# Down-weight sums merged into fewer vector instructions and respread over the pair loop, with vector, scalar and load-queue order adjusted to match

A Trainium2 kernel in raw Bass, reviewed for correctness before it was run.

## The reference

~~~python
import jax, jax.numpy as jnp
from jax import lax
import numpy as np
D_MODEL = 1024
BATCH = 1
SEQ = 1024
DEPTH = 1
DEC_BATCH = 8
DEC_SEQ = 4
PAST_LEN = 8192
PAGE_SIZE = 128
HEAD_DIM = 64
N_HEADS = 8
D_ATTN = N_HEADS * HEAD_DIM
D_CONV = D_MODEL - D_ATTN
CONV_WIDTH = 3
WINDOWS = (128, 512, 2048)
DILATIONS = (1, 4, 16)
MAX_WINDOW = max(WINDOWS)
Q_BLOCK = 128
D_IN = 3 * D_ATTN + 3 * D_CONV
D_FF = -(-8 * D_MODEL // (3 * 256)) * 256
RMS_EPS = 1e-6
ATTN_SCALE = HEAD_DIM ** -0.5
NEG_INF = -1e30
kernel_name = "hymba_longnet_shortconv_step"
def rms_norm(x, g):
    xf = x.astype(jnp.float32)
    y = xf * lax.rsqrt(jnp.mean(xf * xf, axis=-1, keepdims=True) + RMS_EPS)
    return (y * g.astype(jnp.float32)).astype(x.dtype)
def alibi_slopes():
    return jnp.exp2(-8.0 * jnp.arange(1, N_HEADS + 1, dtype=jnp.float32) / N_HEADS)
def _project(xn, w_in):
    b, t, _ = xn.shape
    z = xn @ w_in
    q, k, v, hc, gb, gc = jnp.split(
        z, [D_ATTN, 2 * D_ATTN, 3 * D_ATTN, 3 * D_ATTN + D_CONV, 3 * D_ATTN + 2 * D_CONV], axis=-1)
    heads = lambda a: a.reshape(b, t, N_HEADS, HEAD_DIM)
    return heads(q), heads(k), heads(v), hc, gb, gc
def _short_conv(u_ext, w_conv, t):
    acc = w_conv[0] * u_ext[:, 0:t]
    for i in range(1, CONV_WIDTH):
        acc = acc + w_conv[i] * u_ext[:, i:i + t]
    return acc
def _dilated_prompt(q, k, v, window, dilation, slopes):
    b, s, h, hd = q.shape
    nk = window // dilation
    n_sub = s // dilation
    nb = -(-n_sub // Q_BLOCK)
    lp = nb * Q_BLOCK
    def classes(a, front):
        a = a.reshape(b, n_sub, dilation, h, hd).transpose(0, 2, 1, 3, 4)
        return jnp.pad(a, ((0, 0), (0, 0), (front, lp - n_sub), (0, 0), (0, 0)))
    qb = classes(q, 0).reshape(b, dilation, nb, Q_BLOCK, h, hd)
    kidx = jnp.arange(nb)[:, None] * Q_BLOCK + jnp.arange(Q_BLOCK + nk)[None, :]
    kb = jnp.take(classes(k, nk), kidx, axis=2)
    vb = jnp.take(classes(v, nk), kidx, axis=2)
    s_qk = jnp.einsum('brnqhd,brnkhd->brnhqk', qb, kb) * ATTN_SCALE
    dist = jnp.arange(Q_BLOCK)[:, None] + nk - jnp.arange(Q_BLOCK + nk)[None, :]
    key_sub = kidx - nk
    valid = (dist >= 0)[None] & (dist <= nk)[None] & (key_sub >= 0)[:, None, :]
    bias = -slopes[:, None, None] * (dilation * dist).astype(jnp.float32)[None]
    s_qk = jnp.where(valid[None, None, :, None], s_qk + bias, NEG_INF)
    m = s_qk.max(-1)
    p = jnp.exp(s_qk - m[..., None])
    l = p.sum(-1)
    o = jnp.einsum('brnhqk,brnkhd->brnqhd', p, vb) / jnp.swapaxes(l, -1, -2)[..., None]
    def back(a):
        a = a.reshape((b, dilation, lp) + a.shape[4:])[:, :, :n_sub]
        return jnp.swapaxes(a, 1, 2).reshape((b, s) + a.shape[3:])
    return back(jnp.swapaxes(m, -1, -2)), back(jnp.swapaxes(l, -1, -2)), back(o)
def _dilated_sample(q, k_all, v_all, n_past, window, dilation, slopes):
    t = q.shape[1]
    nk = window // dilation
    j = jnp.arange(nk + 1)
    idx = n_past + jnp.arange(t)[:, None] - dilation * j[None, :]
    valid = idx >= 0
    idx = jnp.maximum(idx, 0)
    kg = k_all[:, idx]
    vg = v_all[:, idx]
    s_qk = (jnp.einsum('bthd,btjhd->bhtj', q, kg) * ATTN_SCALE
            - slopes[:, None, None] * (dilation * j).astype(jnp.float32))
    s_qk = jnp.where(valid, s_qk, NEG_INF)
    m = s_qk.max(-1)
    p = jnp.exp(s_qk - m[..., None])
    l = p.sum(-1)
    o = jnp.einsum('bhtj,btjhd->bthd', p, vg) / jnp.swapaxes(l, 1, 2)[..., None]
    return jnp.swapaxes(m, 1, 2), jnp.swapaxes(l, 1, 2), o
def _merge_branches(parts):
    m = jnp.stack([p[0] for p in parts])
    l = jnp.stack([p[1] for p in parts])
    o = jnp.stack([p[2] for p in parts])
    w = l * jnp.exp(m - m.max(0, keepdims=True))
    return (w[..., None] * o).sum(0) / w.sum(0)[..., None]
def _finish(x, attn_o, conv_o, w_out, norm_ffn_g, w_gate, w_up, w_down):
    b, t, _ = x.shape
    mix = jnp.concatenate([attn_o.reshape(b, t, D_ATTN).astype(x.dtype), conv_o], axis=-1)
    h = x + mix @ w_out
    hn = rms_norm(h, norm_ffn_g)
    return h + (jax.nn.silu(hn @ w_gate) * (hn @ w_up)) @ w_down
def _layer_prompt(x, norm_mix_g, w_in, w_conv, w_out, norm_ffn_g, w_gate, w_up, w_down):
    t = x.shape[1]
    xn = rms_norm(x, norm_mix_g)
    q, k, v, hc, gb, gc = _project(xn, w_in)
    slopes = alibi_slopes()
    qf, kf, vf = q.astype(jnp.float32), k.astype(jnp.float32), v.astype(jnp.float32)
    parts = [_dilated_prompt(qf, kf, vf, w, d, slopes) for w, d in zip(WINDOWS, DILATIONS)]
    attn_o = _merge_branches(parts)
    u = gc * hc
    u_ext = jnp.pad(u, ((0, 0), (CONV_WIDTH - 1, 0), (0, 0)))
    conv_o = gb * _short_conv(u_ext, w_conv, t)
    y = _finish(x, attn_o, conv_o, w_out, norm_ffn_g, w_gate, w_up, w_down)
    keep = min(MAX_WINDOW, t)
    return y, k[:, t - keep:], v[:, t - keep:], u_ext[:, -(CONV_WIDTH - 1):]
def _layer_sample(x, k_buf, v_buf, conv_buf, norm_mix_g, w_in, w_conv, w_out,
                  norm_ffn_g, w_gate, w_up, w_down):
    t = x.shape[1]
    xn = rms_norm(x, norm_mix_g)
    q, k, v, hc, gb, gc = _project(xn, w_in)
    slopes = alibi_slopes()
    n_past = k_buf.shape[1]
    k_all = jnp.concatenate([k_buf.astype(k.dtype), k], axis=1).astype(jnp.float32)
    v_all = jnp.concatenate([v_buf.astype(v.dtype), v], axis=1).astype(jnp.float32)
    qf = q.astype(jnp.float32)
    parts = [_dilated_sample(qf, k_all, v_all, n_past, w, d, slopes)
             for w, d in zip(WINDOWS, DILATIONS)]
    attn_o = _merge_branches(parts)
    u = gc * hc
    u_ext = jnp.concatenate([conv_buf.astype(u.dtype), u], axis=1)
    conv_o = gb * _short_conv(u_ext, w_conv, t)
    y = _finish(x, attn_o, conv_o, w_out, norm_ffn_g, w_gate, w_up, w_down)
    return y, k, v, u_ext[:, -(CONV_WIDTH - 1):]
def setup_inputs(seed: int = 0) -> dict:
    key = jax.random.key(seed)
    ks = jax.random.split(key, 16)
    f32 = jnp.float32
    n_buf = min(MAX_WINDOW, PAST_LEN)
    def nrm(k, shape, scale):
        return jax.random.normal(k, shape, f32) * scale
    return {
        'x_prompt': nrm(ks[0], (BATCH, SEQ, D_MODEL), 1.0),
        'x_sample': nrm(ks[1], (DEC_BATCH, DEC_SEQ, D_MODEL), 1.0),
        'state_attn_k': nrm(ks[2], (DEPTH, DEC_BATCH, n_buf, N_HEADS, HEAD_DIM), 1.0),
        'state_attn_v': nrm(ks[3], (DEPTH, DEC_BATCH, n_buf, N_HEADS, HEAD_DIM), 1.0),
        'state_conv': nrm(ks[4], (DEPTH, DEC_BATCH, CONV_WIDTH - 1, D_CONV), 1.0),
        'norm_mix_g': 1.0 + nrm(ks[5], (DEPTH, D_MODEL), 0.01),
        'w_in': nrm(ks[6], (DEPTH, D_MODEL, D_IN), D_MODEL ** -0.5),
        'w_conv': nrm(ks[7], (DEPTH, CONV_WIDTH, D_CONV), CONV_WIDTH ** -0.5),
        'w_out': nrm(ks[8], (DEPTH, D_ATTN + D_CONV, D_MODEL), (D_ATTN + D_CONV) ** -0.5),
        'norm_ffn_g': 1.0 + nrm(ks[9], (DEPTH, D_MODEL), 0.01),
        'w_gate': nrm(ks[10], (DEPTH, D_MODEL, D_FF), D_MODEL ** -0.5),
        'w_up': nrm(ks[11], (DEPTH, D_MODEL, D_FF), D_MODEL ** -0.5),
        'w_down': nrm(ks[12], (DEPTH, D_FF, D_MODEL), D_FF ** -0.5),
        'norm_final_g': 1.0 + nrm(ks[13], (D_MODEL,), 0.01),
    }
def reference(x_prompt, x_sample, state_attn_k, state_attn_v, state_conv, norm_mix_g, w_in,
              w_conv, w_out, norm_ffn_g, w_gate, w_up, w_down, norm_final_g):
    yp, ys = x_prompt, x_sample
    kp_l, vp_l, cp_l, ks_l, vs_l, cs_l = [], [], [], [], [], []
    for layer in range(DEPTH):
        yp, kp, vp, cp = _layer_prompt(yp, norm_mix_g[layer], w_in[layer], w_conv[layer],
                                       w_out[layer], norm_ffn_g[layer], w_gate[layer],
                                       w_up[layer], w_down[layer])
        ys, ks, vs, cs = _layer_sample(ys, state_attn_k[layer], state_attn_v[layer],
                                       state_conv[layer], norm_mix_g[layer], w_in[layer],
                                       w_conv[layer], w_out[layer], norm_ffn_g[layer],
                                       w_gate[layer], w_up[layer], w_down[layer])
        kp_l.append(kp); vp_l.append(vp); cp_l.append(cp)
        ks_l.append(ks); vs_l.append(vs); cs_l.append(cs)
    y_prompt = rms_norm(yp, norm_final_g)
    y_sample = rms_norm(ys, norm_final_g)
    new_k_prompt = jnp.stack(kp_l)
    new_v_prompt = jnp.stack(vp_l)
    new_conv_prompt = jnp.stack(cp_l)
    new_k_sample = jnp.stack(ks_l)
    new_v_sample = jnp.stack(vs_l)
    new_conv_sample = jnp.stack(cs_l)
    return (y_prompt, y_sample, new_k_prompt, new_v_prompt, new_conv_prompt,
            new_k_sample, new_v_sample, new_conv_sample)
_drawn_inputs = setup_inputs
def setup_inputs(seed=0):
    import zlib
    import numpy as np
    out = dict(_drawn_inputs(seed))
    spreads = {}
    factors = {'norm_mix_g': 3.827,
     'norm_ffn_g': 39.864,
     'norm_final_g': 30.028,
     'state_attn_k': 2.942,
     'state_attn_v': 3.572}
    for name, (base, spread) in spreads.items():
        noise = np.random.default_rng([zlib.crc32(name.encode()), seed]).standard_normal(out[name].shape)
        drawn = base * np.exp(spread * noise) if base else spread * noise
        out[name] = __import__('jax').numpy.asarray(drawn.astype(out[name].dtype))
    for name, factor in factors.items():
        out[name] = (out[name] * factor).astype(out[name].dtype)
    return out
~~~

## The kernel before

This version passed the check below.

Parts that the change does not touch are left out, as marked.

~~~python
from contextlib import ExitStack
import numpy as np
import concourse.bass as bass
from concourse import mybir
F32 = mybir.dt.float32
F32R = mybir.dt.float32r
I32 = mybir.dt.int32
I16 = mybir.dt.int16
ALU = mybir.AluOpType
ACT = mybir.ActivationFunctionType
AX = mybir.AxisListType
P = 128
D = 1024
KT = D // P
PROMPT = 1024
NB, NT = 8, 4
SAMP = NB * NT
TOK = PROMPT + SAMP
NC = 3
CH = TOK // NC
HEADS, HD = 8, 64
DA = HEADS * HD
PAST = 2048
FF = 2816
EPS = 1e-6
LN2, LN3 = float(np.log(2.0)), float(np.log(3.0))
MASKED = -1e30
FT = FF // P
HK = FT // 2
HT = TOK // 2
QC = TOK // 4
SLOPE = [2.0 ** -(h + 1) for h in range(HEADS)]
FAR = 1536
KEYS = 4 * FAR // 16 + PAST - FAR
KBLK = KEYS // P
ROW = KEYS + SAMP
HALF = ROW // 2
QK_UNITS, V_UNITS, CONV_UNITS, OUT_UNITS = 8, 4, 12, 8
# ... lines 39 to 41 left out
RING = 3
STAGE = 2
SLOTS = 2 * RING
RAWS = 4
PAIR_FIRST, PAIR_END = 4, 20
PAIRS = list(range(PAIR_FIRST, PAIR_END, 2))
QK_JOBS = QK_UNITS * NC
VT = PROMPT // P + 1
V_JOBS = 2 * VT
CONV_JOBS = CONV_UNITS * NC
IN_JOBS = QK_JOBS + V_JOBS + CONV_JOBS
def f32(ap):
    return ap.bitcast(F32)
def build(nc, xT, w, gains, taps, conv_state, state_k, state_v, yT, kT, v_out, conv_tail):
    with ExitStack() as ctx:
        def sb(name, shape, dt=F32):
            return ctx.enter_context(nc.sbuf_tensor(name, shape, dt))
        def sem(name):
            return ctx.enter_context(nc.semaphore(name))
        with nc.sbuf_tensor("qk_place", [P, KT * TOK], F32R) as qk_place:
# ... lines 62 to 69 left out
        with nc.sbuf_tensor("late", [P, 2, KT, TOK], F32) as late:
            pass
        with nc.sbuf_tensor("combo", [P, 2, 4, 4 * HT], F32R) as combo:
# ... lines 73 to 75 left out
        with nc.sbuf_tensor("early", [P, 2, 4, TOK], F32) as early:
            pass
        with nc.sbuf_tensor("combo_b", [P, 2, 2, 4 * HT], F32R) as combo_b:
# ... lines 79 to 84 left out
        with ExitStack() as ffn:
            def over(name, shape, dt=F32):
                return ffn.enter_context(nc.sbuf_tensor(name, shape, dt))
            with nc.sbuf_tensor("third", [P, 8 * HT], F32) as third:
                pass
            combo_c = over("combo_c", [P, 2, 4 * HT], F32R)
            with nc.sbuf_tensor("norms", [P, 3, 4, HT], F32) as norms:
# ... lines 92 to 96 left out
        with nc.sbuf_tensor("v_buf", [P, 2, 2048], F32) as v_buf:
# ... lines 98 to 128 left out
        MOVING = {"P1": A11, "P2": A12, "P3": S4, "P4": A22, "P5": S1, "P6": S2, "P7": S3}
# ... lines 130 to 169 left out
        down_raw = [raw2[:, 0:512], raw2[:, 512:1024], t1, t2, w_stage[:, 0, 0:512], w_stage[:, 0, 512:1024],
                    w_stage[:, 1, 0:512], w_stage[:, 1, 512:1024]]
        sums_buf = norm_row[:, 0:2048]
        y_last = place(("a", 4), 4).rearrange("p (k t) -> p k t", k=KT)
        sq_half = [place(("e", 0)), place(("e", 1))]
# ... lines 175 to 226 left out
        ps = ctx.enter_context(nc.psum_tensor("ps", [P, 8, 512], F32))
        qk_d = nc.dram_tensor("qk_d", [QK_UNITS, 2, P, PROMPT], F32).ap()
        h_d = nc.dram_tensor("h_d", [2, P, FT, HT], F32).ap()
        t_d = nc.dram_tensor("t_d", [HK, P, 2048], F32).ap()
        res_d = nc.dram_tensor("res_d", [P, KT, TOK], F32).ap()
# ... lines 232 to 279 left out
        t_made, gate1, gate2, up2, hidden1, hidden2, dve_lo = (
            sem(n) for n in ("t_made", "gate1", "gate2", "up2", "hidden1", "hidden2", "dve_lo"))
        w_sums, act_sums, down_low, down_put = sem("w_sums"), sem("act_sums"), sem("down_low"), sem("down_put")
        last_ss = sem("last_ss")
        sub_done, sub_put = sem("sub_done"), sem("sub_put")
# ... lines 285 to 307 left out
        def half_unit(f, product):
            if f == 0:
                return raw("gate" if product == "G" else "up", f)
            if product[0] == "A":
                return {"1": raw("gate", f)[:, 512:1024], "2": resid[:, 7360:7872], "3": resid[:, 7872:8384],
                        "4": raw("gate", f + 1)[:, 768:1024]}[product[1]]
            g, u = raw("gate", f), raw("up", f)
            first_t, second_t = weight_t(f)
            return {"P1": g[:, 0:512], "P2": g[:, 512:1024], "P6": second_t, "P7": u[:, 0:512], "P5": first_t,
# ... lines 317 to 379 left out
        def _(sp):
# ... lines 381 to 435 left out
            for i in range(V_JOBS):
# ... lines 437 to 441 left out
                if i == 1:
                    unit(CONV0 + 2)
                if vb and tt in SCORES_BEHIND:
                    for m in SCORES_BEHIND[tt]:
                        load_keys(m + 2)
# ... lines 447 to 532 left out
            sp.wait_ge(y_out, 16)
            def load_raw(what, f):
                at, no = RAW_AT[what, f], RAW_NO[what, f]
                if no == 1 and at < STAGE:
                    sp.wait_ge(w_split, 2 * (FFN0 - STAGE + at) + 2)
                elif no > 1:
# ... lines 539 to 541 left out
                sp.dma_start(raws[at], w[FFN0 + LOAD[what, f]]).then_inc(raw_in[at], 16)
            def store_hidden(h, f):
                sp.wait_ge((hidden1, hidden2)[h], f + 1)
                if f >= 2:
                    sp.wait_ge(h_out[h][f % 2], 16 * (f // 2))
                sp.dma_start(h_d[h, :, f, :].rearrange("p (x t) -> p x t", x=2), b2_of(f) if h else b1[f % 2]
                             ).then_inc(h_out[h][f % 2], 16)
            def load_sums(k):
                if k:
                    sp.wait_ge(scratch_out, 16 * (KT + k))
                else:
                    sp.wait_ge(dve_lo, FIRST_PARTS + 4)
                for x in range(2):
                    sp.dma_start(sums_buf[:, 1024 * x:1024 * x + 1024], w[DOWN0 + HK * x + k]).then_inc(sums_in, 16)
            def store_sums(k):
                sp.wait_ge(w_sums, 4 * k + 4)
                sp.dma_start(t_d[k], sums_buf).then_inc(scratch_out, 16)
            def put_away(k):
                sp.dma_start(res_d[:, k, :], res[:, k, :]).then_inc(scratch_out, 16)
            def load_hidden(name, piece):
                i, j = int(name[1]) - 1, int(name[2]) - 1
                k, n = 4 * piece, 3 if piece == 2 else 4
                f = HK * j + k
                sp.dma_start(place(HOME[name][k], n).rearrange("p (k t) -> p k t", k=n),
                             h_d[i, :, f:f + n, :]).then_inc(part_in_a[name][piece], 16)
            def load_down(n):
                s = STEP_ORDER[n]
                i, k = divmod(s, HK)
                if n >= DOWN_RAWS:
                    low_ready(sp, STEP_ORDER[n - DOWN_RAWS], 0)
                product = DOWN_PRODUCTS[i]
# ... lines 573 to 578 left out
            for f in range(2):
                load_raw("gate", f)
                load_raw("up", f)
            load_raw("gate", 2)
            store_hidden(0, 0)
            store_hidden(1, 0)
            sp.wait_ge(y_done, 2 * KT)
            put_away(0)
            put_away(1)
            load_raw("up", 2)
            load_raw("gate", 3)
            store_hidden(1, 1)
            put_away(2)
            put_away(3)
            load_raw("up", 3)
            put_away(4)
            put_away(5)
            store_hidden(0, 1)
            load_raw("gate", 4)
            put_away(6)
            put_away(7)
            store_hidden(0, 2)
            store_hidden(1, 2)
            load_raw("up", 4)
            sp.wait_ge(scratch_out, 16 * KT)
            load_raw("gate", 5)
            load_raw("up", 5)
            for a in PAIRS:
                n = a + 2
                sums, done = DOWN_SUMS[a], DOWN_SUMS.get(a - 2, ())
                store_hidden(0, a - 1)
                store_hidden(1, a - 1)
                if len(done) > 1:
                    store_sums(done[1])
                    load_sums(sums[0])
                load_raw(*(("gate", n) if n < PAIR_END else ("up", n)))
                if a == PAIR_FIRST:
                    load_sums(0)
                load_raw(*(("up", n) if n < PAIR_END else ("gate", n)))
                if a > PAIR_FIRST:
                    store_sums(sums[0])
                    load_sums(sums[0] + 1)
                if n < PAIR_END:
                    load_raw("gate", n + 1)
                load_raw("up", n + 1)
                if a == PAIR_FIRST:
                    store_sums(0)
                    load_sums(1)
                store_hidden(0, a)
                store_hidden(1, a)
            store_hidden(0, PAIR_END - 1)
            store_hidden(1, PAIR_END - 1)
            load_raw("gate", FT - 1)
            store_sums(HK - 1)
            sp.wait_ge(sub_done, SUBS * len(PAIRS))
            split_ready(sp, (PAIR_END - 1, "P3"))
            for k in range(KT):
                sp.dma_start(res[:, k, :], res_d[:, k, :]).then_inc(x_in[k], 16)
            store_hidden(0, FT - 2)
            store_hidden(1, FT - 2)
            sp.wait_ge(scratch_out, 16 * (KT + HK))
            split_ready(sp, (FT - 2, "P3"))
            split_ready(sp, (FT - 2, "P7"))
# ... lines 642 to 688 left out
        def _(pool):
# ... lines 690 to 742 left out
            for u in range(3, OUT0):
                straight(u)
                if u >= CONV0 + 5 and (u - CONV0 - 5) % 3 == 0:
                    conv_low((u - CONV0 - 5) // 3)
            def spread_reciprocals(t):
# ... lines 748 to 793 left out
            def weight_sums(f):
                g, u = raw("gate", f), raw("up", f)
                raw_ready(pool, "gate", f)
                raw_ready(pool, "up", f)
                if f == PAIR_END:
                    split_ready(pool, (f - 2, "P5"))
                    pool.wait_ge(t_made, T_BASE[f])
# ... lines 801 to 817 left out
            def third_sum(f):
                u = raw("up", f)
                pool.wait_ge(pair_sum, pair_sums(f, "t", 0))
                pool.tensor_tensor(u[:, 0:512], u[:, 512:1024], u[:, 0:512], ALU.subtract).then_inc(t_made, 1)
# ... lines 822 to 867 left out
            for a in PAIRS:
# ... lines 869 to 876 left out
                for product in ("P7", "P5", "P4", "P3"):
                    weight_low(a + 1, product)
                if a + 2 < PAIR_END:
                    pair_ahead(a + 2)
            f = PAIR_END
            weight_low(f, "P1")
            weight_sums(f)
# ... lines 884 to 914 left out
        def _(pe):
# ... lines 916 to 1003 left out
            for tt in range(VT - 1):
# ... lines 1005 to 1009 left out
                for k in range(KT):
                    u = k // 2
                    if tt == 0 and k % 2 == 0:
                        unit_ready(QK_UNITS + u)
                    wc = slice(512 * (k % 2), 512 * (k % 2) + 512)
# ... lines 1015 to 1323 left out
            def sub_jobs(a, name):
                split_ready(pe, (a, name))
                at = half_slots(a, name).start
                for i, p in enumerate(SUB_SLOTS[name[1]]):
# ... lines 1328 to 1337 left out
                    for k in range(2):
                        wk = slice(at + 256 * i + P * k, at + 256 * i + P * k + P)
                        hi, lo = w_hi_row[:, wk], w_lo_row[:, wk]
                        pe.matmul(out, hi, x_hi[:, k, :], start=(k == 0 and first), stop=False, skip_group_check=not first)
                        pe.matmul(out, hi, x_lo[:, k, :], start=False, stop=False, skip_group_check=not first)
                        mm = pe.matmul(out, lo, x_hi[:, k, :], start=False, stop=(k == 1), skip_group_check=not first)
                    mm.then_inc(sub_done, 1)
            def bank_free(i, m):
# ... lines 1346 to 1353 left out
                else:
                    pe.wait_ge(hidden1, FT)
                if DOWN_PRODUCTS[i] == "P7" and m == 0:
                    pe.wait_ge(last_done, KT)
            def down_tile(s, m, x):
# ... lines 1359 to 1361 left out
                out, wk, tk = ps[:, 2 * m + x, 0:QC], slice(P * m, P * m + P), slice(QC * x, QC * x + QC)
                pe.matmul(out, w_h[:, wk], x_h[:, tk], start=(fresh and k == 0), stop=False, skip_group_check=not fresh)
                pe.matmul(out, w_h[:, wk], x_l[:, tk], start=False, stop=False, skip_group_check=not fresh)
                return pe.matmul(out, w_l[:, wk], x_h[:, tk], start=False, stop=(k == HK - 1), skip_group_check=not fresh)
# ... lines 1366 to 1431 left out
        def _(act):
# ... lines 1433 to 1573 left out
            def keep_p1(f):
# ... lines 1575 to 1577 left out
                copy(b1[f % 2], two_banks(bank_of(f))).then_inc(p1_kept, 1)
            def keep_u2(f):
                act.wait_ge(gate_done, GATE_NO[f, "P6"])
                if f not in PAIRED:
# ... lines 1582 to 1584 left out
                copy(b2_of(f), two_banks(bank_of(f))).then_inc(u2_kept, 1)
            def keep_p7(f):
                act.wait_ge(gate_done, GATE_NO[f, "P7"])
                if f > 1:
# ... lines 1589 to 1605 left out
            def weight_high(f, product):
# ... lines 1607 to 1609 left out
                elif product in ("U", "P3"):
                    raw_ready(act, "up", f)
                elif product == "A1":
                    raw_ready(act, "gate", f)
                elif product == "A4":
                    raw_ready(act, "gate", f + 1)
                elif product[0] == "A":
                    act.wait_ge(pair_sum, pair_sums(f, "blocks", 2 if product == "A2" else 3))
                elif f in PAIRED and product in ("P7", "P4"):
                    act.wait_ge(t_made, pair_t_made(f, 3 if product == "P7" else 4))
                elif f in PAIRED:
# ... lines 1621 to 1688 left out
            for k in range(2):
                combo_high(S2, y11, k, S2_AT[k])
            keep_p7(1)
            for k in range(2, 4):
                combo_high(S2, y11, k, S2_AT[k])
# ... lines 1694 to 1700 left out
            for k in range(2):
                combo_high(S4, y12, k, S4_AT[k])
            keep_u2(1)
            weight_high(2, "P7")
            weight_high(2, "P6")
# ... lines 1706 to 1712 left out
            weight_high(2, "P3")
            keep_u2(2)
            def block_high(n):
                act.wait_ge(act_sums, (3, 5, 6, 8)[n])
                which = ("s3", "s1", "s2", "s4")[n]
                copy(second[which][0], block_f[(2, 1, 0, 2)[n]]).then_inc(hi_done, 1)
            def next_high(a, n):
                if a < PAIR_END:
                    weight_high(a + PAIR_ORDER[n][0], PAIR_ORDER[n][1])
                else:
                    weight_high(a, PRODUCTS_AHEAD[n])
            silu_first(2)
            keep_p7(2)
            weight_high(3, "P1")
            weight_high(3, "P2")
            weight_high(3, "P6")
            weight_high(3, "P7")
            silu_second(2)
            weight_high(3, "P5")
            weight_high(3, "P4")
            keep_p1(3)
            weight_high(3, "P3")
            silu_first(3)
            next_high(PAIR_FIRST, 0)
            block_high(0)
            keep_u2(3)
            block_high(1)
            keep_p7(3)
            next_high(PAIR_FIRST, 1)
            block_high(2)
            next_high(PAIR_FIRST, 2)
            next_high(PAIR_FIRST, 3)
            next_high(PAIR_FIRST, 4)
            silu_second(3)
            block_high(3)
            next_high(PAIR_FIRST, 5)
            for a in PAIRS:
                keep_p1(a)
                keep_p1(a + 1)
                weight_high(a, "A3")
                weight_high(a, "P7")
                weight_high(a, "A4")
                keep_u2(a)
                weight_high(a, "P5")
                weight_high(a, "P4")
                keep_u2(a + 1)
                weight_high(a, "P3")
                silu_first(a)
                weight_high(a + 1, "P7")
                keep_p7(a)
                weight_high(a + 1, "P5")
                silu_first(a + 1)
# ... lines 1765 to 1768 left out
                next_high(a + 2, 1)
                keep_p7(a + 1)
                next_high(a + 2, 2)
                next_high(a + 2, 3)
                next_high(a + 2, 4)
                silu_second(a + 1)
                next_high(a + 2, 5)
            for f in range(PAIR_END, FT - 1):
                keep_p1(f)
                weight_high(f, "P3")
                silu_first(f)
                weight_high(f + 1, "P1")
                keep_u2(f)
                weight_high(f + 1, "P2")
                keep_p7(f)
                weight_high(f + 1, "P6")
                weight_high(f + 1, "P7")
# ... lines 1786 to 1790 left out
            silu_first(FT - 1)
            keep_u2(FT - 1)
            down_highs(0)
            down_highs(1)
            keep_p7(FT - 1)
            down_highs(2)
            down_highs(3)
# ... lines 1798 to 1800 left out
            def late_square(h, m):
                act.wait_ge(down_put, (TILES[4] - 4, TILES[6] - 4)[h] + m + 1)
                if h == 0 and m == 0:
                    for i in range(2):
                        act.wait_ge(h_out[0][i], 16 * HK)
# ... lines 1806 to 1856 left out
        def _(dve):
# ... lines 1858 to 1978 left out
            for j in range(QK_JOBS + V_JOBS):
# ... lines 1980 to 1990 left out
                src = out32[:, j % OUT_RING, :]
                if j < QK_JOBS and QK_ORDER[j][1] == NC - 1:
                    n = QK_ORDER[j][0]
                    if n == 0:
# ... lines 1995 to 2011 left out
                if j >= QK_JOBS:
                    next(tables, None)
                if j >= QK_JOBS and (j - QK_JOBS) % 2:
                    for m in SCORES_BEHIND.get((j - QK_JOBS) // 2, ()):
                        put_own(m + 2)
# ... lines 2017 to 2235 left out
            def first_gate(f):
                dve.wait_ge(gate_done, GATE_NO[f, "P2"])
                dve.wait_ge(p1_kept, f)
                dve.tensor_tensor(b1[f % 2], two_banks(4), b1[f % 2], ALU.add).then_inc(gate1, 1)
            def second_up(f):
                dve.wait_ge(gate_done, GATE_NO[f, "P5"])
                dve.wait_ge(p7_kept, f)
# ... lines 2243 to 2260 left out
            def third_weight_sum():
                g, u = raw("gate", 2), raw("up", 2)
                raw_ready(dve, "gate", 2)
                raw_ready(dve, "up", 2)
                split_ready(dve, (1, "P5"))
                split_ready(dve, (1, "P6"))
                dve.wait_ge(t_made, 4)
                dve.tensor_tensor(t1, u[:, 0:512], g[:, 0:512], ALU.subtract).then_inc(t_made, 1)
            def third_weight_sums():
                u = raw("up", 2)
                dve.wait_ge(t_made, 5)
                dve.tensor_tensor(t2, u[:, 512:1024], t1, ALU.subtract).then_inc(t_made, 1)
                dve.tensor_tensor(u[:, 0:512], u[:, 512:1024], u[:, 0:512], ALU.subtract).then_inc(t_made, 1)
            def put_sub(a, p):
# ... lines 2275 to 2284 left out
                dve.tensor_tensor(out, ps[:, 4 if p in ("p1", "p6", "p5", "p3") else 5, 0:QC], out, ALU.add).then_inc(sub_put, 1)
            def pair_t_sums(f):
                g, u = raw("gate", f), raw("up", f)
                first_t, second_t = weight_t(f)
                raw_ready(dve, "gate", f)
                raw_ready(dve, "up", f)
                if f == PAIR_FIRST:
                    split_ready(dve, (f - 1, "P5"))
# ... lines 2293 to 2299 left out
            def pair_second_sums(a):
                w11, w21, w12, w22 = (raw("gate", a + x)[:, 512 + 256 * k:768 + 256 * k] for x in range(2) for k in range(2))
                raw_ready(dve, "gate", a)
                raw_ready(dve, "gate", a + 1)
                if a > PAIR_FIRST:
                    split_ready(dve, (a - 2, "A3"))
                dve.tensor_tensor(pair_t[0], w12, w11, ALU.subtract).then_inc(pair_sum, 1)
                dve.tensor_tensor(pair_t[2], w22, w12, ALU.subtract).then_inc(pair_sum, 1)
                dve.wait_ge(pair_sum, pair_sums(a, "blocks", 0))
                dve.tensor_tensor(pair_t[1], w22, pair_t[0], ALU.subtract).then_inc(pair_sum, 1)
                dve.wait_ge(pair_sum, pair_sums(a, "blocks", 2))
                dve.tensor_tensor(pair_t[3], w21, pair_t[1], ALU.subtract).then_inc(pair_sum, 1)
            def block_step(n):
                (x11, x12), (x21, x22) = ([corner(kq, tq) for kq in range(2)] for tq in range(2))
# ... lines 2314 to 2330 left out
                elif n == 2:
                    block_low(1)
                    step(f2, f32(x12[0]), f32(x12[1]), ALU.add)
                    block_low(2)
                    step(f2, f2, f0, ALU.subtract, 7)
                else:
                    block_low(3)
            def block_low(n):
                which = second[("s3", "s1", "s2", "s4")[n]]
                dve.wait_ge(hi_done, FIRST_PARTS + n + 1)
                dve.tensor_tensor(which[1], block_f[(2, 1, 0, 2)[n]], f32(which[0]), ALU.subtract).then_inc(dve_lo, 1)
            def weight_quarters(k):
                b = sums_buf
                return [b[:, 512 * q:512 * q + 512] for q in range(4)]
            def first_down_sums(k):
                w11, w12, w21, w22 = weight_quarters(k)
                dve.wait_ge(sums_in, 32 * (k + 1))
                dve.tensor_tensor(w11, w12, w11, ALU.subtract).then_inc(w_sums, 1)
                dve.tensor_tensor(w12, w22, w12, ALU.subtract).then_inc(w_sums, 1)
            def second_down_sums(k):
                w11, w12, w21, w22 = weight_quarters(k)
                dve.wait_ge(w_sums, 4 * k + 1)
                dve.tensor_tensor(w22, w22, w11, ALU.subtract).then_inc(w_sums, 1)
                dve.wait_ge(w_sums, 4 * k + 3)
                dve.tensor_tensor(w21, w21, w22, ALU.subtract).then_inc(w_sums, 1)
            def hidden_sums(k):
                a11, a21, a22, s1 = (place(HOME[n][k]) for n in ("a11", "a21", "a22", "s1"))
                piece_ready(dve, "a21", k)
                piece_ready(dve, "a22", k)
                dve.tensor_tensor(s1, a21, a22, ALU.add).then_inc(act_sums, 1)
                low_ready(dve, k, 1)
                dve.tensor_tensor(a21, a11, a21, ALU.subtract).then_inc(act_sums, 1)
                dve.wait_ge(act_sums, BLOCK_SUMS + 3 * k + 1)
                dve.tensor_tensor(a11, s1, a11, ALU.subtract).then_inc(act_sums, 1)
            def fourth_sum(k):
                piece_ready(dve, "a12", k)
                low_ready(dve, DOWN_PRODUCTS.index("P5") * HK + k, 1)
                dve.wait_ge(act_sums, BLOCK_SUMS + 3 * HK)
                dve.tensor_tensor(place(HOME["s1"][k]), place(HOME["a12"][k]), place(HOME["a11"][k]), ALU.subtract
# ... lines 2370 to 2397 left out
            def last_means(q):
                dve.wait_ge(last_summed, q + 1)
                sums = ps[:, 1:6:2, 0] if q == 3 else ps[:, COLUMN_BANK[q], 0:3]
                dve.tensor_scalar(r_last[:, q, :], sums, 1.0 / D, EPS, ALU.mult, ALU.add).then_inc(norm_mean, 1)
            def last_reciprocals(q):
                dve.wait_ge(norm_root, 2 + q + 1)
# ... lines 2404 to 2484 left out
            third_weight_sums()
            second_gate(1)
            first_low(2, "P7")
            first_low(2, "P6")
            second_up(1)
            for k in range(4):
                combo_low(28, y12, S4, k)
            first_hidden(1)
            first_gate(2)
            second_up(2)
            second_gate(2)
            first_hidden(2)
            first_gate(3)
            block_step(0)
            block_step(1)
            pair_t_sums(PAIR_FIRST)
            second_up(3)
            pair_second_sums(PAIR_FIRST)
            block_step(2)
            second_gate(3)
            first_hidden(3)
            pair_t_sums(PAIR_FIRST + 1)
            block_step(3)
            for a in PAIRS:
                b, n = a + 1, a + 2
                sums = DOWN_SUMS[a]
                put_sub(a, "p1")
                put_sub(a, "p2")
                put_sub(a, "p6")
                put_sub(a, "p7")
                if a > PAIR_FIRST:
                    first_down_sums(sums[0])
                put_sub(a, "p5")
                put_sub(a, "p4")
                if a > PAIR_FIRST:
                    second_down_sums(sums[0])
                put_sub(a, "p3")
                second_up(a)
                if n < PAIR_END:
                    pair_t_sums(n)
                second_gate(a)
                if a == PAIR_FIRST:
                    first_down_sums(sums[0])
                    second_down_sums(sums[0])
                first_hidden(a)
                if n < PAIR_END:
                    pair_second_sums(n)
                if len(sums) > 1:
                    first_down_sums(sums[1])
                second_up(b)
                if n < PAIR_END:
                    pair_t_sums(n + 1)
                second_gate(b)
                first_hidden(b)
                if len(sums) > 1:
                    second_down_sums(sums[1])
            for f in range(PAIR_END, FT):
                first_gate(f)
                second_up(f)
                second_gate(f)
                first_hidden(f)
            for k in range(HK):
                hidden_sums(k)
                down_lows(POOL_STEPS + k)
                if POOL_STEPS + k == HK + 2:
                    for m in range(4):
                        put_down(0, m)
            for n in range(POOL_STEPS + HK, DOWN_STEPS):
                step = STEP_ORDER[n]
                i, k = divmod(step, HK)
                down_lows(step)
                if DOWN_PRODUCTS[i] == "P5":
# ... lines 2557 to 2617 left out
QK_ORDER = [(n, c) for n in range(QK_UNITS) for c in range(NC)]
OUT_ORDER = [(n, c) for c in range(4) for n in (0, 1)] + [(2, c) for c in range(4)] + [
    (n, c) for h in range(2) for n in range(3, OUT_UNITS) for c in (2 * h, 2 * h + 1)]
OUT_JOBS = len(OUT_ORDER)
HALF_END = [max(j for j, (n, c) in enumerate(OUT_ORDER) if c // 2 == h) + 1 for h in range(2)]
COLUMNS_BEHIND, ROWS_BEHIND = HALF_END[0] + 1, HALF_END[0] + 3
RSTD_BANK = [6, 0]
HALF_TILES = [0, P, QC - P]
CONV_RING = 5
OUT_RING = 4
IN_BANK = 2
OWN_BANK = IN_BANK + (VT - 1) % 6
STEPS = 4 * KT
FIRST_KEYS_BEHIND = [1, 2]
SCORES_BEHIND = {1: (0, 1), 5: (2, 3)}
LATE_SCORES_BEHIND = {3: (4, 5), 11: (6, 7)}
VALUES_BEHIND = {3: (0, 1, 2), 11: (3, 4, 5, 6), 18: (7, 8, 9), 22: (10, 11, 12), 25: (13,)}
VALUE_ROOM = [0, 1, 2, 3, 0, 1, 2, 0, 1, 4, 0, 1, 4, 0]
VALUES_LOADED = [16, 16, 32, 32, 32, 32, 48, 48, 48, 80, 64, 64, 112, 80]
VALUES_GONE = [0, 0, 0, 0, 1, 2, 3, 5, 6, 7, 8, 9, 10, 11]
PRODUCTS = ["P1", "P2", "P6", "P7", "P5", "P4", "P3"]
FIRST_GATES = [(0, "G1"), (0, "U1"), (1, "P1"), (1, "P2"), (0, "G2"), (0, "U2"), (1, "P7"), (2, "P1"), (1, "P4"), (1, "P6"),
               (2, "P2"), (1, "P5"), (2, "P7"), (2, "P6"), (1, "P3"), (2, "P5"), (2, "P4"), (2, "P3")]
FIRST_POS = {(0, "G"): 0, (0, "U"): 2, (1, "P1"): 4, (1, "P2"): 5, (1, "P7"): 10, (2, "P1"): 11, (1, "P4"): 6, (1, "P6"): 7,
             (2, "P2"): 8, (1, "P5"): 9, (2, "P7"): 12, (2, "P6"): 13, (1, "P3"): 14, (2, "P5"): 15, (2, "P4"): 16, (2, "P3"): 17}
SUB_SLOTS = {"1": ("p1", "p2"), "2": ("p6", "p7"), "3": ("p5", "p4"), "4": ("p3",)}
SUB_ORDER = [p for name in "1234" for p in SUB_SLOTS[name]]
SUBS = len(SUB_ORDER)
BLOCK_LOWS = {"p7": 1, "p5": 2, "p6": 3, "p3": 4}
PAIR_ORDER = [(0, "P1"), (1, "P1"), (0, "A1"), (0, "P6"), (0, "A2"), (1, "P6"), (0, "A3"), (0, "P7"), (0, "A4"), (0, "P5"),
              (0, "P4"), (0, "P3"), (1, "P7"), (1, "P5"), (1, "P4"), (1, "P3")]
PRODUCTS_AHEAD = ["P1", "P2", "P6", "P7", "P5", "P4"]
PAIRED = range(PAIR_FIRST, PAIR_END)
ORDER = FIRST_GATES + [(3, n) for n in PRODUCTS] + [(a + x, n) for a in PAIRS for x, n in PAIR_ORDER] + [
    (f, n) for f in range(PAIR_END, FT) for n in PRODUCTS]
LOADS = [(what, f) for f in range(FT) for what in ("gate", "up")]
LOAD = {what: i for i, what in enumerate(LOADS)}
DOWN0 = FFN0 + len(LOADS)
RAW_AT = {(what, f): (2 * f + x) % 3 for f in range(PAIR_FIRST) for x, what in enumerate(("gate", "up"))}
RAW_AT.update({(what, f): 2 * (1 - x) + f % 2 for f in PAIRED for x, what in enumerate(("gate", "up"))})
RAW_AT.update({("up", PAIR_END): 2, ("gate", PAIR_END): 0, ("up", FT - 1): 1, ("gate", FT - 1): 0})
RAW_LOADS = [[what for what in RAW_AT if RAW_AT[what] == at] for at in range(RAWS)]
RAW_NO = {what: i + 1 for loads in RAW_LOADS for i, what in enumerate(loads)}
GATED = {f: i + 1 for i, f in enumerate((1, 2, 3, 20, 21))}
THIRD_BASE = 4 * (PAIR_FIRST - 1)
T_BASE = {f: 4 * (i - 1) + (2 * len(PAIRED) if f >= PAIR_END else 0) for f, i in GATED.items()}
BLOCK_SUMS, FIRST_PARTS = 8, 32
DOWN_SUMS = {4: (0,), 6: (1,), 8: (2,), 10: (3,), 12: (4,), 14: (5, 6), 16: (7, 8), 18: (9, 10)}
POS, GATE_NO, HI_NO, LO_NO, GATE_AT, SUB_AT = {}, {}, {}, {}, {}, {}
DVE_LOWS = [(2, "P2"), (1, "P5"), (2, "P7"), (2, "P6")]
def sub_no(a, p):
    return SUBS * ((a - PAIR_FIRST) // 2) + SUB_ORDER.index(p) + 1
def pair_sums(f, kind, i):
    return 8 * ((f - PAIR_FIRST) // 2) + (3 if kind == "blocks" else 1 + 6 * (f % 2)) + i
def pair_t_made(f, i):
    return THIRD_BASE + 4 * ((f - PAIR_FIRST) // 2) + {3: 1, 4: 3}[i] + f % 2
def lay_out():
    pos, no, splits = 0, 0, []
    for what in ORDER:
        if what[1][0] != "A":
            no += 1
            GATE_NO[what] = no
    for what in ORDER:
# ... lines 2681 to 2697 left out
DOWN_POS = lay_out()
DOWN_PRODUCTS = ["P1", "P6", "P5", "P3", "P2", "P7", "P4"]
CHAIN_STARTS = ["P1", "P2", "P7"]
DOWN_STEPS = len(DOWN_PRODUCTS) * HK
LAST_STEP = DOWN_STEPS - HK
DOWN_RAWS = 8
POOL_STEPS = 6
FIRST_SUMS = 3
DOWN_FROM = {"P1": "a11", "P6": "a11", "P5": "s1", "P3": "s1", "P2": "a12", "P7": "a21", "P4": "a22"}
W_PLAIN = {"P1": (0, 0), "P3": (1, 1), "P2": (1, 0)}
W_SUMS = {"P5": 0, "P7": 1, "P4": 2, "P6": 3}
HOME = {"a11": [("a", i) for i in range(8, 19)],
# ... lines 2710 to 2713 left out
EXTRA = [(("a", 8), ("a", 10)), (("a", 12), ("a", 14)), (("a", 16), ("a", 0)), (("a", 2), ("b", 11)), (("b", 13), ("a", 18))]
SUMS_NO = {(n, k): 3 * k + x for k in range(HK) for n, x in (("P5", 1), ("P7", 2), ("P6", 3))}
SUMS_NO.update({("P3", k): 3 * HK + k + 1 for k in range(HK)})
SPLIT = ["P2", "P4"]
TILES = [4 * (i + len([n for n in DOWN_PRODUCTS[:i] if n in SPLIT])) for i in range(len(DOWN_PRODUCTS))]
EXTRA_NO = {HK * i + SLOTS + e: e for i in (4, 6) for e in range(len(EXTRA))}
RING_STEPS = [x for x in range(DOWN_STEPS) if x not in EXTRA_NO]
RING_NO = {x: r for r, x in enumerate(RING_STEPS)}
def step_order():
    out = []
    for i, product in enumerate(DOWN_PRODUCTS):
        for k in range(HK if product not in SPLIT else SLOTS):
            out.append(HK * i + k)
            if product in SPLIT and k < HK - SLOTS:
                out.append(HK * i + SLOTS + k)
    return out
STEP_ORDER = step_order()
AT = {x: n for n, x in enumerate(STEP_ORDER)}
PUTS_BEHIND = {25: 1, 36: 2, 47: 3, 69: 5}
LATE_BEHIND = {48: [(0, 0)], 54: [(0, 1)], 49: [(0, 2), (0, 3)], 75: [(1, 0)], 70: [(1, 1)], 76: [(1, 2)], 71: [(1, 3)]}
PARTS_BEHIND = {61: [0, 1], 62: [2, 3]}
PART_PUT = [TILES[4], TILES[4] + 4, TILES[6], TILES[6] + 4]
COLUMN_BANK, ROW_BANK = [0, 0, 2], [2, 4, 6, 2]
def raw_used(what, f):
    if f == 0:
        return [(0, "G" if what == "gate" else "U")]
    if what == "up":
        return [(f, "P3"), (f, "P7")]
    return [(f, "P4")]
MADE = [(n, k) for n in ("y11", "y12", "y21", "y22", "s3") for k in range(4)] + [
# ... lines 2744 to 2746 left out
FIRST_LOWS = {"P7": 16, "P6": 20, "P5": 24, "P3": 28}
OUT_BANKS = 4
# ... lines 2749 to 2764 left out
ROWS_STORED = [rows_stored_by(j) for j in sorted(range(QK_JOBS + V_JOBS - OUT_RING, QK_JOBS + V_JOBS), key=lambda j: j % OUT_RING)]
def fills():
    out, step_fills, sums_fill = [], {}, {}
    def step(t):
# ... lines 2769 to 2771 left out
        for h in range(2):
            for k0 in (0, 4) if i >= 4 else (0,):
                step_fills[t].append(len(out))
                out.append((t, h, k0, min(i + 1 - k0, 4)))
    def sums(u):
        sums_fill[u] = len(out)
        out.append((2 * u + 2, 2, 0, 2))
    for g in range(STEPS // KT + 1):
        b = KT * g
        if g:
            sums(4 * g - 2)
            step(b - 2)
            step(b - 1)
# ... lines 2785 to 2787 left out
        if g:
            sums(4 * g - 1)
        if b < STEPS:
            sums(4 * g)
            step(b + 2)
            step(b + 3)
            sums(4 * g + 1)
            step(b + 4)
            step(b + 5)
    return out, step_fills, sums_fill
FILLS, STEP_FILLS, SUMS_FILL = fills()
def fills_through(t):
    return STEP_FILLS[t if t % KT else t + 1][-1] + 1
def copied_by(f):
    t, h, k0, nk = FILLS[f]
    if t >= STEPS - 2:
        return 1 if (t, h, k0) in ((STEPS - 2, 2, 0), (STEPS - 2, 0, 4), (STEPS - 2, 1, 0), (STEPS - 1, 0, 0),
                                   (STEPS - 1, 1, 4)) else 0
    return 1 if h < 2 and (k0 or t % KT < 2 and h == 0) else 0
def copies(f):
    return copied_by(f), sum(1 for g in range(f + 1) if copied_by(g) == copied_by(f))
def copied_through(t, by):
    return sum(1 for f in range(fills_through(t)) if copied_by(f) == by)
COPIED = [sum(1 for f in range(len(FILLS)) if copied_by(f) == by) for by in range(2)]
# ... lines 2812 to 2820 left out
def weight_units(w_in, w_out, w_gate, w_up, w_down):
# ... lines 2822 to 2829 left out
    units += [tile(w_out, P * n) for n in range(KT)]
    units += [tile({"gate": w_gate, "up": w_up}[what], P * f) for what, f in LOADS]
    units += [w_down[P * f:P * f + P, :] for f in range(FT)]
    return np.ascontiguousarray(np.stack(units))
# ... lines 2834 to 2837 left out
def kernel(x_prompt, x_sample, state_attn_k, state_attn_v, state_conv, norm_mix_g, w_in, w_conv, w_out,
# ... lines 2839 to 2856 left out
    args = [nc.dram_tensor(f"in_{n}", v.shape, F32, kind="ExternalInput").ap() for n, v in arrays.items()]
    args += [nc.dram_tensor(f"out_{n}", s, F32, kind="ExternalOutput").ap() for n, s in outs.items()]
# ... lines 2859 to 2870 left out
~~~

## The change

The four Winograd-style sums of each down-projection weight block cost four vector instructions. The change makes the first two into one instruction over a two-level pattern, so `w_sums` advances by three per block. It redistributes the eleven blocks over the pair iterations through `DOWN_SUMS`, leaving the second pair free and giving the fifth pair two. Around the first pairs and the end of each pair with two blocks it also brings the PSUM evacuations (`keep_u2`, `keep_p7`, `second_up`, `second_gate`) ahead of work that is less urgent.

~~~diff
--- before.py
+++ after.py
@@ -553,9 +553,9 @@
                     sp.wait_ge(dve_lo, FIRST_PARTS + 4)
                 for x in range(2):
                     sp.dma_start(sums_buf[:, 1024 * x:1024 * x + 1024], w[DOWN0 + HK * x + k]).then_inc(sums_in, 16)
             def store_sums(k):
-                sp.wait_ge(w_sums, 4 * k + 4)
+                sp.wait_ge(w_sums, 3 * k + 3)
                 sp.dma_start(t_d[k], sums_buf).then_inc(scratch_out, 16)
             def put_away(k):
                 sp.dma_start(res_d[:, k, :], res[:, k, :]).then_inc(scratch_out, 16)
             def load_hidden(name, piece):
@@ -610,21 +610,21 @@
                 store_hidden(1, a - 1)
                 if len(done) > 1:
                     store_sums(done[1])
                     load_sums(sums[0])
+                if a - 2 == PAIR_FIRST:
+                    store_sums(0)
+                    load_sums(1)
                 load_raw(*(("gate", n) if n < PAIR_END else ("up", n)))
+                load_raw(*(("up", n) if n < PAIR_END else ("gate", n)))
                 if a == PAIR_FIRST:
                     load_sums(0)
-                load_raw(*(("up", n) if n < PAIR_END else ("gate", n)))
-                if a > PAIR_FIRST:
+                if sums and a > PAIR_FIRST:
                     store_sums(sums[0])
                     load_sums(sums[0] + 1)
                 if n < PAIR_END:
                     load_raw("gate", n + 1)
                 load_raw("up", n + 1)
-                if a == PAIR_FIRST:
-                    store_sums(0)
-                    load_sums(1)
                 store_hidden(0, a)
                 store_hidden(1, a)
             store_hidden(0, PAIR_END - 1)
             store_hidden(1, PAIR_END - 1)
@@ -1733,12 +1733,12 @@
             keep_p1(3)
             weight_high(3, "P3")
             silu_first(3)
             next_high(PAIR_FIRST, 0)
+            keep_u2(3)
             block_high(0)
-            keep_u2(3)
+            keep_p7(3)
             block_high(1)
-            keep_p7(3)
             next_high(PAIR_FIRST, 1)
             block_high(2)
             next_high(PAIR_FIRST, 2)
             next_high(PAIR_FIRST, 3)
@@ -2342,17 +2342,17 @@
             def weight_quarters(k):
                 b = sums_buf
                 return [b[:, 512 * q:512 * q + 512] for q in range(4)]
             def first_down_sums(k):
-                w11, w12, w21, w22 = weight_quarters(k)
+                halves = sums_buf.rearrange("p (q x n) -> p q x n", q=2, x=2)
+                first = sums_buf[:, 0:1024].rearrange("p (x n) -> p x n", x=2)
                 dve.wait_ge(sums_in, 32 * (k + 1))
-                dve.tensor_tensor(w11, w12, w11, ALU.subtract).then_inc(w_sums, 1)
-                dve.tensor_tensor(w12, w22, w12, ALU.subtract).then_inc(w_sums, 1)
+                dve.tensor_tensor(first, halves[:, :, 1, :], first, ALU.subtract).then_inc(w_sums, 1)
             def second_down_sums(k):
                 w11, w12, w21, w22 = weight_quarters(k)
-                dve.wait_ge(w_sums, 4 * k + 1)
+                dve.wait_ge(w_sums, 3 * k + 1)
                 dve.tensor_tensor(w22, w22, w11, ALU.subtract).then_inc(w_sums, 1)
-                dve.wait_ge(w_sums, 4 * k + 3)
+                dve.wait_ge(w_sums, 3 * k + 2)
                 dve.tensor_tensor(w21, w21, w22, ALU.subtract).then_inc(w_sums, 1)
             def hidden_sums(k):
                 a11, a21, a22, s1 = (place(HOME[n][k]) for n in ("a11", "a21", "a22", "s1"))
                 piece_ready(dve, "a21", k)
@@ -2496,10 +2496,10 @@
             first_hidden(2)
             first_gate(3)
             block_step(0)
             block_step(1)
+            second_up(3)
             pair_t_sums(PAIR_FIRST)
-            second_up(3)
             pair_second_sums(PAIR_FIRST)
             block_step(2)
             second_gate(3)
             first_hidden(3)
@@ -2511,34 +2511,36 @@
                 put_sub(a, "p1")
                 put_sub(a, "p2")
                 put_sub(a, "p6")
                 put_sub(a, "p7")
-                if a > PAIR_FIRST:
+                if sums and a > PAIR_FIRST:
                     first_down_sums(sums[0])
                 put_sub(a, "p5")
                 put_sub(a, "p4")
-                if a > PAIR_FIRST:
+                if sums and a > PAIR_FIRST:
                     second_down_sums(sums[0])
                 put_sub(a, "p3")
                 second_up(a)
                 if n < PAIR_END:
                     pair_t_sums(n)
                 second_gate(a)
-                if a == PAIR_FIRST:
-                    first_down_sums(sums[0])
-                    second_down_sums(sums[0])
                 first_hidden(a)
                 if n < PAIR_END:
                     pair_second_sums(n)
+                second_up(b)
                 if len(sums) > 1:
                     first_down_sums(sums[1])
-                second_up(b)
-                if n < PAIR_END:
+                elif n < PAIR_END:
                     pair_t_sums(n + 1)
                 second_gate(b)
                 first_hidden(b)
                 if len(sums) > 1:
+                    if n < PAIR_END:
+                        pair_t_sums(n + 1)
                     second_down_sums(sums[1])
+                if a == PAIR_FIRST:
+                    first_down_sums(0)
+                    second_down_sums(0)
             for f in range(PAIR_END, FT):
                 first_gate(f)
                 second_up(f)
                 second_gate(f)
@@ -2661,9 +2663,9 @@
 GATED = {f: i + 1 for i, f in enumerate((1, 2, 3, 20, 21))}
 THIRD_BASE = 4 * (PAIR_FIRST - 1)
 T_BASE = {f: 4 * (i - 1) + (2 * len(PAIRED) if f >= PAIR_END else 0) for f, i in GATED.items()}
 BLOCK_SUMS, FIRST_PARTS = 8, 32
-DOWN_SUMS = {4: (0,), 6: (1,), 8: (2,), 10: (3,), 12: (4,), 14: (5, 6), 16: (7, 8), 18: (9, 10)}
+DOWN_SUMS = {4: (0,), 6: (), 8: (1,), 10: (2,), 12: (3, 4), 14: (5, 6), 16: (7, 8), 18: (9, 10)}
 POS, GATE_NO, HI_NO, LO_NO, GATE_AT, SUB_AT = {}, {}, {}, {}, {}, {}
 DVE_LOWS = [(2, "P2"), (1, "P5"), (2, "P7"), (2, "P6")]
 def sub_no(a, p):
     return SUBS * ((a - PAIR_FIRST) // 2) + SUB_ORDER.index(p) + 1
~~~

## The check

The check is the build for the chip, then a run in the instruction-level simulator with its race detector on. The run must end, and the outputs must be finite and agree with the reference within bounds. The ways it can end:

A. it passes
B. a data race: two accesses to the same memory (SBUF, PSUM or DRAM) that nothing orders, a PSUM bank conflict among them
C. a semaphore race: a wait that different increments can meet, or an increment or clear that is not ordered with a wait and can change what the wait sees
D. deadlock or hang: instructions wait on each other for ever, whether the build finds the cycle, the simulator stops, or the run times out
E. NaN or inf turns up in an output or on the way
F. wrong values: finite, but they differ from the reference by more than the check allows
G. a read of memory that was never written or still holds another tile's data, or an access out of bounds
H. the build refuses the kernel: no space, an operand or instruction that the hardware rules do not allow, or a check of the builder such as low-precision accumulation
I. the chip stops the program with an error

## The review, before the run

**The merged subtract.** `halves[:, :, 1, :]` names columns 512–1023 and 1536–2047 (w12, w22). `first` names 0–511 and 512–1023 (w11, w12). The result is w12−w11 in quarter 0 and w22−w12 in quarter 1, as before, so `W_SUMS` still matches `t_d`. All operands have shape [128, 2, 512]. The output covers columns that in0 also reads, at another index. Element i is written at column i, while in0 reads column 512+i or 1024+i, so every shared word is read 512 elements before it is written. The Trainium skill's VectorE perf-mode page gives fp32 `tensor_tensor` only the one-element mode, so no second port runs half a tensor ahead. The remaining risk is a builder that refuses partial overlap.

**`w_sums`.** There is one increment in `first_down_sums` and two in `second_down_sums`, three per block. The waits are 3k+1 (covers w11, and the read of w22 before w22 is overwritten), 3k+2 (w22 before w21) and 3k+3 in `store_sums`. All increments come from the vector engine in block order.

**Block coverage.** SP loads block 0 at a=4. At a=6 it stores 0 and loads 1, at 8 stores 1 and loads 2, at 10 stores 2 and loads 3, at 12 stores 3 and loads 4. At 14 it stores 4, loads 5, stores 5, loads 6. At 16 it handles 6/7 and 7/8, at 18 8/9 and 9/10, and `store_sums(HK - 1)` stores 10. The vector engine consumes 0 at the end of a=4, none at 6, 1 at 8, 2 at 10, then (3,4), (5,6), (7,8), (9,10). Each block is handled once, in order. The empty tuple is guarded by `if sums and a > PAIR_FIRST` and `len(sums) > 1`.

**Buffer reuse.** `load_sums(k)` waits `scratch_out` ≥ 16·(8+k), so the previous store has finished reading. Block 0 still waits `dve_lo` ≥ 36. The vector engine waits `sums_in` ≥ 32(k+1), with only one block in flight.

**Deadlock, SP against vector.**
- At a=6, `store_sums(0)` now blocks gate 8. It needs the vector engine's end of a=4, which needs only raws 6 and 7 and block 0, all issued at a=4.
- At a=12, block 4 is loaded before gate 15 and up 15, and `first_down_sums(4)` follows `pair_second_sums(14)`. SP's prior wait, block 3, is met earlier in the same vector trip.
- At a=14 the pattern is the one the old code already used at 16 and 18.

**Late `pair_t_sums(n + 1)`.** This is the place deserving least trust, because Pool and ACT wait on it.
- Its counts keep their order: t of n (1, 2), blocks (3–6), t of n+1 (7, 8), as `pair_sums` expects.
- ACT first needs it in `next_high(a + 2, 5)`, the P6 of a+3, which is after `silu_second(a + 1)`.
- `next_high` 3 and 4 need only t of a+2 and the blocks, which are still made before `second_gate(b)`.
- Pool does `weight_low(a + 1, ...)` through P3 before `pair_ahead(a + 2)`, so the products that `second_gate(b)` waits for do not sit behind it. A hidden wait of `second_gate(b)` on Pool work inside `pair_ahead` could close a cycle. Nothing visible points to one.

**Before the loop.**
- `second_up(3)` now precedes `pair_t_sums(4)`. It waits for (3, P5) and `p7_kept`. `pair_t_sums(4)` already waited for the split of (3, P5), so Pool cannot have put that low part behind it.
- On ACT, `keep_u2(3)` precedes `block_high(0)`. It needs PE's (3, P6), whose weights were split earlier.
- `keep_p7(3)` precedes `block_high(1)`. The vector engine needs `block_high(1)` only in `block_step(2)`, after `second_up(3)`.
- The block order, hence `hi_done`, is unchanged.

**Races and numerics.** Each `keep_*` and `second_*` sequence keeps its own order, so the PSUM handshakes count as before. The arithmetic is the same subtraction in the same precision. DRAM scratch waits still end at 16·(KT+HK).

A 84, B 3, C 1, D 6, E 0.5, F 2, G 0.5, H 2.5, I 0.5

Forecast: A

## The result

The version passed the check. It also gave the right result on a Trainium2 chip.

## Which parts matter

Each of these was run through the same check:

- the change without its part at lines 557 to 618 (from `sp.wait_ge(w_sums, 4 * k + 4)`) of the kernel before: was refused by the build ("IndexError: tuple index out of range /   line 2858, in kernel: build(nc, *args) /   line 379, in build: @block.sync")
- the change without its part at lines 624 to 1740 (from `if a == PAIR_FIRST:`) of the kernel before: failed with a data race ("RaceCondition: Single-core race (core 0) / READ(norms) without proper synchronization with prior op WRITE(norms) that updates sums_in to 48, but this READ only waited on sums_in >= 32. Both are SDMA packets (numbered per (queue, engine) ring, over the whole run, in the order their producers registered them): prior is packets on HWDGE queue of SP (qSPDynamicHW) engines 0,1,2,3,4,5,6,7,8,9,10,11,12,13,14,15 (#210 on engine 0); current is packets on HWDGE queue of SP (qSPDynamicHW) engines 0,1,2,3,4,5,6,7,8,9,10,11,12,13,14,15 (#216 on engine 0): same ring ")
- the change without its part at lines 2346 to 2501 (from `w11, w12, w21, w22 = weight_quarters(k)`) of the kernel before: failed with a data race ("RaceCondition: Single-core race (core 0) / WRITE(norms) without proper synchronization with prior op READ(norms) that updates scratch_out to 144, but this WRITE only waited on scratch_out >= 128. The prior op is SDMA packets on HWDGE queue of SP (qSPDynamicHW) engines 0,1,2,3,4,5,6,7,8,9,10,11,12,13,14,15 (#213 on engine 0). / Prior Instruction I-439 :  SP DMACopy wait:S[w_sums]>=3 out=[dt.float32@t_d_set:[[2048, 128], [1, 2048]]] in=[dt.float32@norms_set:[[6336, 128], [1, 2048]]] queue=qSPDynamicHW mode=Copy oob_is_err=True cce_op=AluOpType.bypass singl")

## Why

**The merged subtract.** `halves[:, :, 1, :]` picks columns 512–1023 and 1536–2047, and `first` picks 0–511 and 512–1023. The two rows are therefore w12−w11 and w22−w12, the values the two old instructions made. The output shares columns 512–1023 with what row 0 reads as in0. Row 0 reads column 512+i at element i, and row 1 writes it 512 elements later. Had the rows run in the other order, w12 would have been replaced before w11's difference used it (not run).

**The count of `w_sums`.** A block now gives three increments: one from `first_down_sums` and two from `second_down_sums`. `dve.wait_ge(w_sums, 3 * k + 1)` orders the first of those two after the merged result, and `dve.wait_ge(w_sums, 3 * k + 2)` orders w21 after w22. `sp.wait_ge(w_sums, 3 * k + 3)` holds the store for all three.

A run shows what a mismatch costs. With the old four-instruction arithmetic and the new store wait, the race detector stopped on a write to `norms` against the store that waits `S[w_sums]>=3`. Block 0's fourth subtract, into w21, is the fitting writer. The store is released by the third increment while the fourth subtract is still to come. `load_sums(1)` cannot be the writer, because it waits for 16·(8+1) = 144, and the reported write had waited only for 128.

**One store and one load per block.** The store of block 0 and the load of block 1 moved from the trip a=4 to the top of a=6, under `if a - 2 == PAIR_FIRST:`. The old copy had to go. In the run that kept both, a read of `norms` had waited only for `sums_in >= 32`, which does not order it after a write that brings `sums_in` to 48. Block 0's two loads make 32, and 48 is the first half of block 1. The second `store_sums(0)` passes its wait at once, because `w_sums` already stands at 3, and can read `sums_buf` while `load_sums(1)` fills it.

**The empty trip.** `DOWN_SUMS[6]` is `()`. Without the part holding SP's guard `if sums and a > PAIR_FIRST:`, the build stopped with "IndexError: tuple index out of range" inside `@block.sync`. The vector engine's guards were not left out in any run. Its unguarded `sums[0]` would index the same empty tuple at a=6 (not run).

**Reuse of `sums_buf`.** For k > 0, `sp.wait_ge(scratch_out, 16 * (KT + k))` holds the load of block k until the store of block k−1 has landed. The first load waits for `dve_lo` to reach 36.

**No cycle at the new early stores.**
- At a=6 SP runs `store_hidden(0, 5)` and `store_hidden(1, 5)` before `store_sums(0)`. In the vector engine's trip a=4, block 0's subtracts come directly after `first_hidden(5)`. If `first_hidden` raises `hidden1`, as the names suggest, the new wait adds those subtracts and the load of block 0 that they wait for, which SP issued in its trip a=4.
- At a=14 `store_sums(4)` sits behind `pair_t_sums(15)`, whose raw loads SP issued in its trip a=12.
- ACT reaches `next_high(a + 2, 5)` only after `silu_second(a + 1)`, so nothing printed before it in ACT's order needs the `pair_t_sums(n + 1)` that moved behind `first_hidden(b)`. Pool's use of those sums lies partly in lines not printed.

**Not settled.** No run left out the vector pair loop's reordering or the new `DOWN_SUMS`. ACT's `keep_*` order and the move of `second_up(3)` were left out only together with parts that failed for other reasons. That they are safe rests on the whole version passing and on the order of the code. Several waits lie in lines not printed.

## On a chip

A simulator pass does not by itself show that the merged subtract, whose output partly covers its own input, behaves on silicon as one ascending loop. The Trainium skill's VectorE perf-mode page supports it: an fp32 `tensor_tensor` has no mode that starts a second port half a tensor ahead. The reported run on a Trainium2 chip gave the right result.

## The review in hindsight

The forecast was right. Two steps decided it. One was the count "three per block", matched against 3k+1, 3k+2 and 3k+3. The other was the list of loads, stores and subtracts per trip, which ends with "Each block is handled once, in order". The runs with a part left out broke exactly those two properties, and the guard for the empty tuple that the review also named.

The deadlock step at a=6 was thinner than it could have been. It says the vector engine's end of a=4 "needs only raws 6 and 7 and block 0", which skips the scalar and tensor engines' work behind `second_gate(5)` and `first_hidden(5)`. The stronger argument was in SP's own order: `store_hidden(0, a - 1)` and `store_hidden(1, a - 1)` come earlier in the same trip and already wait for hidden block 5.

## What to carry to other kernels

When instructions are merged, recount the increments per trip and change every wait on that semaphore, in all engines, together: the old subtracts against the new store wait gave a race. When a store and reload of a shared buffer move to another trip, check that the old copy is gone, because a second store passes a wait already met and can read the buffer during the next load. When a schedule table gains an empty entry, guard every place that would index the empty entry.
